# A change to a kernel

A Trainium2 kernel in raw Bass. Each change is traced through the code before it is run; then its result is given, and at the end why.

## The inputs

From the reference program:

~~~python
D_MODEL = 1024
BATCH = 1
SEQ = 1024
DEPTH = 2
GRID_W = 64
D_GROUP = 256
N_GROUPS = 4
D_MIX = N_GROUPS * D_GROUP
HEAD_DIM = 64
CONV_A_WIDTH = 31
CONV_B_WIDTH = 3
SWA_Q_HEADS = D_GROUP // HEAD_DIM
SWA_KV_HEADS = 2
SWA_WINDOW = 128
SWA_BLOCK = 128
NA_HEADS = D_GROUP // HEAD_DIM
NA_KH_MAX = 8
NA_KW = 16
ROPE_THETA = 10000.0
EPS = 1e-6
NEG_INF = -1e30
SPLIT_SIZES = (
    D_GROUP, D_GROUP, D_GROUP,
    D_GROUP, D_GROUP, D_GROUP, D_GROUP,
    SWA_Q_HEADS * HEAD_DIM, SWA_KV_HEADS * HEAD_DIM,
    SWA_KV_HEADS * HEAD_DIM, D_GROUP,
    NA_HEADS * HEAD_DIM, NA_HEADS * HEAD_DIM,
    NA_HEADS * HEAD_DIM, D_GROUP,
)
D_IN = sum(SPLIT_SIZES)
RET_HEADS = 4
RET_QK_DIM = 64
RET_V_DIM = 128
RET_CHUNK = 128
DIFF_HEADS = 4
DIFF_HEAD_DIM = 64
DIFF_V_DIM = 2 * DIFF_HEAD_DIM
Q_BLOCK = 128
FFN_HIDDEN = ((int(math.ceil(8 * D_MODEL / 3)) + 255) // 256) * 256
NORM_EPS = 1e-6
RET_Q_W = RET_HEADS * RET_QK_DIM
RET_V_W = RET_HEADS * RET_V_DIM
def setup_inputs(seed=0):
    out = dict(first_inputs(seed))
    for name, value in second_inputs(seed + 1).items():
        if name != "x":
            out[name + "_2"] = value
    return out
def setup_inputs(seed=0):
    import zlib
    import numpy as np
    out = dict(_drawn_inputs(seed))
    spreads = {}
    factors = {'conv_a_b': 2.81,
     'ln_a_b': 5.202,
     'swa_sink': 8.0,
     'na_rpb': 5.578,
     'ret_norm_2': 5.15,
     'diff_norm_2': 3.987,
     'ffn_norm_2': 2.963,
     'final_norm_2': 2.85}
    for name, (base, spread) in spreads.items():
        noise = np.random.default_rng([zlib.crc32(name.encode()), seed]).standard_normal(out[name].shape)
        drawn = base * np.exp(spread * noise) if base else spread * noise
        out[name] = __import__('jax').numpy.asarray(drawn.astype(out[name].dtype))
    for name, factor in factors.items():
        out[name] = (out[name] * factor).astype(out[name].dtype)
    return out
~~~

## The kernel

This version passes the check below. Parts that the changes do not touch are left out, as marked.

~~~python
from contextlib import ExitStack
import numpy as np
import concourse.bass as bass
from concourse import mybir
F32 = mybir.dt.float32
F32R = mybir.dt.float32r
I32 = mybir.dt.int32
ALU = mybir.AluOpType
ACT = mybir.ActivationFunctionType
P = 128
S = 1024
HALF = 512
D = 1024
KC = D // P
NB = S // P
# ... lines 16 to 109 left out
    def __init__(self, handle, per, before=0, between=0):
        self.handle, self.per, self.before, self.between = handle, per, before, between
    def at(self, stack, l, n):
        base = self.before + (DEPTH * self.per[0] + self.between if stack else 0)
        return l * self.per[stack] + (base + n)
# ... lines 115 to 120 left out
        self.engine, self.handle, self.n = engine, handle, 0
# ... lines 122 to 178 left out
def build(nc, x_in, w_in, w_ffn, par_in, lam_in, rpb_in, c_ident, c_rope, c_gqa, c_na, c_ret, c_alibi, out):
    ctx = ExitStack()
    with ctx:
# ... lines 182 to 224 left out
        prior = small[:, 88:96]
# ... lines 226 to 313 left out
        raw_heads = signal("raw_heads", 0, ad["rounds"])
        head_sq = signal("head_sq", 0, ad["rounds"])
        head_rooted = signal("head_rooted", 0, ad["rounds"] - 1)
        headed = signal("headed", both["rounds"], ad["rounds"])
# ... lines 318 to 347 left out
        pool_step = ctx.enter_context(nc.semaphore("pool_step"))
# ... lines 349 to 524 left out
        def _(pool):
            work = Chain(pool, pool_step)
            def head_root(l, n):
                mean, part = pool_work[:, 0:4], pool_work[:, 4:8]
                pool.wait_ge(head_sq.handle, head_sq.at(1, l, n + 1))
                if n:
                    pool.wait_ge(headed.handle, headed.at(1, l, n))
# ... lines 532 to 696 left out
        def _(pe):
# ... lines 698 to 808 left out
            def attention(stack, l, kind, p0, g0, r0, value, width):
# ... lines 810 to 915 left out
                def weigh_pair(u):
                    n, t = units[u]
                    tiles = tiles_of_round(kind, n)
                    if t == 0 and n >= 1:
                        pe.wait_ge(taken_out.handle, taken_out.at(stack, l, r0 + n))
# ... lines 921 to 935 left out
                def turn_back(n):
                    pe.wait_ge(headed.handle, headed.at(stack, l, r0 + n + 1))
                    if kind == "dif":
                        bank = dif_back_bank(n)
                        bank_free(bank)
                        state["bank"][bank] = (mixed_out, r0 + n + 1)
                    else:
                        bank, count = back_place(n) if kind == "na" else (4, state["p"])
                        pe.wait_ge(biased.handle, biased.at(stack, l, p0 + count))
                        state["back"] = (r0 + n + 1, bank)
# ... lines 946 to 1197 left out
        def _(act):
# ... lines 1199 to 1215 left out
                                   ).then_inc(squared_x.handle, 1)
                    squares(c, post(c), bank=4)
                    if c < 4:
                        split([c])
                act.wait_ge(done.handle, done.at(stack, l, n + KC))
                split([7])
            def take_factor(wait, slot=None, of=slice(5, 7)):
                act.wait_ge(spread_ready.handle, wait)
                to = rfac[:, :] if slot is None else st[:, slot, :]
                act.activation(to, ps[:, of, :], ACT.Copy).then_inc(fac_ready.handle, 1)
            def first_half_diagonal(wait):
                act.wait_ge(root_ready.handle, wait)
                for b in range(NB // 2):
                    last = act.activation(st_r[:, DIAG, b * P:(b + 1) * P], ident, ACT.Identity,
                                          scale=small[:, 8 + b:9 + b])
                last.then_inc(half_diag.handle, 1)
            def take_values(stack, l, k0, to):
                for g in range(2):
                    act.wait_ge(vt_ready.handle, vt_ready.at(stack, l, k0 + g + 1))
                    act.activation(to(g), ps[:, 4 + g, :].rearrange("p (b c) -> p b c", b=4), ACT.Copy
                                   ).then_inc(vt_taken.handle, 1)
            def key_hi(stack, l, kind, c):
                source, hi, _ = key_parts(kind, c)
                act.activation(hi, source, ACT.Copy).then_inc(qk_hi.handle, 1)
            def query_hi(stack, l, kind, n, p0=0):
                if n >= 2:
                    act.wait_ge(scored.handle, scored.at(stack, l, p0 + pieces_before(kind, n - 1)))
                source, hi, _ = query_parts(kind, n)
                act.activation(hi, source, ACT.Copy).then_inc(qk_hi.handle, 1)
            def dif_query_hi(l, n):
                if n >= 2:
                    act.wait_ge(scored.handle, scored.at(1, l, pieces_before("dif", n - 1)))
                act.activation(dif_q_hi[:, n % 2], st[:, 4:8, n * P:(n + 1) * P], ACT.Copy).then_inc(dif_hi.handle, 1)
            def attention(stack, l, kind, p0, g0, r0):
                maps = 2 if kind == "dif" else 1
                units = [(n, t) for n in range(NB) for t in range(4)]
                state = {"g": 0, "p": 0}
                def exps(u):
                    n, t = units[u]
                    tiles = tiles_of_round(kind, n)
                    if t % 2 == 0:
                        state["p"] += 2 * len(pieces_of(kind, tiles))
                    act.wait_ge(biased.handle, biased.at(stack, l, p0 + state["p"] - (1 - t % 2)))
                    e = exp_buffer(kind, u)[:, 0:len(tiles) * P]
                    act.activation(e, e, ACT.Exp, bias=negm[:, n % 2, t:t + 1], scale=-1.0,
                                   accum_out=lsum[:, n % 2, t:t + 1]).then_inc(expd.handle, 1)
                    if kind == "gqa" and t == 3:
                        act.wait_ge(sink_ready.handle, sink_ready.at(stack, l, n + 1))
                        act.activation(esink, comb, ACT.Exp).then_inc(sink_exp.handle, 1)
                def exp_of(u, j):
                    n, t = units[u]
                    m, i = 2 * u + j, 2 * t + j
                    act.wait_ge(biased.handle, biased.at(stack, l, p0 + m + 1))
                    e = exp_buffer(kind, m)[:, 0:(n + 1) * P]
                    act.activation(e, e, ACT.Exp, bias=negm[:, n % 2, i:i + 1], scale=-1.0,
                                   accum_out=lsum[:, n % 2, i:i + 1]).then_inc(expd.handle, 1)
                def groups(u, i):
                    n, t = units[u]
                    for group in groups_of(tiles_of_round(kind, n))[i:i + 1]:
                        g = state["g"]
                        act.wait_ge(turned.handle, turned.at(stack, l, g0 + g + 1))
                        w = len(group) * P
                        act.activation(turned_buffer(kind, g)[:, 0:w], ps[:, turn_bank(kind, i), 0:w], ACT.Copy
                                       ).then_inc(turned_out.handle, 1)
                        state["g"] += 1
                def copy_heads(n):
                    act.wait_ge(weighted.handle, weighted.at(stack, l, r0 + n + 1))
                    if n >= 2:
                        act.wait_ge(headed.handle, headed.at(stack, l, r0 + n - 1))
                    act.activation(raw_buffer(n), ps[:, 7, :], ACT.Copy).then_inc(raw_heads.handle, 1)
                def square_heads(n, heads):
                    act.wait_ge(raw_heads.handle, raw_heads.at(stack, l, n + 1))
                    raw = raw_buffer(n)
                    for t in heads:
                        last = act.activation(unread[:, t * P:(t + 1) * P], raw[:, t * P:(t + 1) * P], ACT.Square,
                                              scale=rinv[:, n % 2, 2 * t:2 * t + 1], accum_out=ssq[:, t:t + 1])
                    if heads[-1] == 3:
                        last.then_inc(head_sq.handle, 1)
                def dif_step(u):
                    if 1 <= u < len(units) + 1:
# ... lines 1296 to 1311 stand in the diff
                            act.activation(st[:, 4:8, n * P:(n + 1) * P], ps[:, dif_back_bank(n), :].rearrange("p (c q) -> p c q", c=4),
                                           ACT.Identity, scale=cur[:, C_DN:C_DN + 1]).then_inc(mixed_out.handle, 1)
                    if u % 4 == 1 and 2 <= u // 4 + 1 < NB:
                        dif_query_hi(l, u // 4 + 1)
                def step(u):
                    if kind == "na" and 2 <= u < len(units) + 2:
                        exps(u - 2)
                    if 3 <= u < len(units) + 3:
                        groups(u - 3, 0)
                        groups(u - 3, 1)
                    if kind == "gqa" and 1 <= u < len(units) + 1:
                        exps(u - 1)
                    if u % 4 == 1 and 2 <= u // 4 + 1 < NB:
                        query_hi(stack, l, kind, u // 4 + 1, p0)
                if kind == "dif":
                    return [lambda u=u: dif_step(u) for u in range(STEPS)]
                return [lambda u=u: step(u) for u in range(STEPS)]
            act.dma_start(par[:, 0:NPAR], par_in).then_inc(par_in_sem.handle, 16)
            for c in range(KC):
                act.dma_start(xt[:, c, :], x_in[c, :, :]).then_inc(x_in_sem[c].handle, 16)
            act.wait_ge(pool_own, 1)
            act.activation(small[:, 96:97], ones[:, 0:1], ACT.Exp)
            act.wait_ge(par_in_sem.handle, 16)
            for c in range(KC):
                act.wait_ge(x_in_sem[c].handle, 16)
                split_hi(0, lambda c: xt[:, c, :], lambda c: par[:, O_FIRST + c:O_FIRST + c + 1], chunks=[c])
            act.dma_start(ident, c_ident).then_inc(const_in.handle, 16)
            for c in range(KC):
                if c >= 3:
                    act.wait_ge(dve_own, c - 2)
                squares(c, bank=4 + 2 * (c % 2))
            act.dma_start(mask_gqa[:, :], c_gqa).then_inc(mask_in.handle, 16)
            act.dma_start(st[:, 6, 0:DEPTH * 4 * HD], lam_in).then_inc(lam_sem.handle, 16)
            for l in range(DEPTH):
                act.wait_ge(cur_ready.handle, cur_ready.at(0, l, 1))
                take_factor(spread_ready.at(0, l, 1), of=slice(4, 6))
                act.dma_start(x_kept, xt[:, KC - KEPT:KC, :]).then_inc(x_put.handle, 16)
                act.dma_start(st[:, 21:23, :], c_rope.rearrange("a p n -> p a n")).then_inc(rope_in.handle, 32)
                for i, slot in enumerate((19, 20, 17)):
                    act.wait_ge(taken.handle, taken.at(0, l, i + 1))
                    for a in range(4):
                        to = 32 * (a ^ 1)
                        act.dma_start(st[to:to + 32, i, :], st[32 * a:32 * a + 32, slot, :]).then_inc(swapped[i].handle, 16)
                if l == 0:
                    act.wait_ge(lam_exp.handle, 1)
                    act.activation(small[:, 4:8], small[:, 0:4], ACT.Exp).then_inc(lam_exp.handle, 1)
                for i in range(2):
                    act.wait_ge(taken.handle, taken.at(0, l, 4 + 2 * i + 1))
                    act.activation(st[:, (9, 11)[i], :], st[:, (9, 11)[i], :], ACT.Tanh, scale=0.5
                                   ).then_inc(tanh_ready.handle, 1)
                    if i == 0:
                        v3 = lambda slot, g: st[:, slot, g * HALF:(g + 1) * HALF].rearrange("p (b c) -> p b c", b=4)
                        take_values(0, l, 0, lambda g: v3(18, g))
                act.wait_ge(roped.handle, roped.at(0, l, 3))
                act.wait_ge(lo_ready.handle, lo_ready.at(0, l, 0))
                act.wait_ge(x_put.handle, x_put.at(0, l, 16))
                key_hi(0, l, "gqa", 0)
                query_hi(0, l, "gqa", 0)
                query_hi(0, l, "gqa", 1)
                steps = attention(0, l, "gqa", 0, 0, 0)
                for n in range(8, 19):
                    if n > 8:
                        for work in share("gqa", steps, n - 9):
                            work()
                    if n < 16:
                        act.wait_ge(taken.handle, taken.at(0, l, n + 1))
                        act.activation(st[:, 10 + n % 2, :], st[:, 8 + n % 2, :], ACT.Tanh, scale=0.5
                                       ).then_inc(tanh_ready.handle, 1)
                act.wait_ge(scored.handle, scored.at(0, l, ag["pieces"]))
                act.dma_start(xt[:, KC - KEPT:KC, :], x_kept).then_inc(x_back.handle, 16)
                raw = rpb_in[bass.ds(l, 1), :, :].rearrange("a g c -> (a g) c")[:, GRID_W - 1:GRID_W - 1 + GRID_W * (SKEW - 1)
                                                                                ].rearrange("g (q s) -> q g s", s=SKEW - 1)
                rows = bias_rows[l]
                for to, of in ((rows[0:64], raw), (rows[64:128, 1:4 * ND], raw[:, 0:4 * ND - 1]),
                               (rows[64:128, 0:1], raw[:, 0:1])):
                    act.dma_start(to, of[:, :, 0:GRID_W]).then_inc(rows_in.handle, 16)
                for c in range(2):
                    act.wait_ge(centred.handle, centred.at(0, l, c + 1))
                    act.activation(st[:, 14 + c, :], st[:, 12 + c, :], ACT.Square).then_inc(lnsq_ready.handle, 1)
                take_factor(spread_ready.at(0, l, 2), slot=10)
# ... lines 1392 to 1670 left out
        def _(dve):
# ... lines 1672 to 1798 left out
            def attention(stack, l, kind, p0, g0, r0, bias, finish):
# ... lines 1800 to 1857 left out
                def heads(n):
# ... lines 1859 to 1873 left out
                    if n >= (1 if kind == "dif" else 2):
                        dve.wait_ge(back.handle, back.at(stack, l, r0 + n - (0 if kind == "dif" else 1)))
                    to = head_buffer(kind, n)[:, 0:4 * width].rearrange("p (t e) -> p t e", t=4)
                    factors = factor.unsqueeze(2).broadcast_to([P, 4, width])
                    if kind == "dif":
                        dve.tensor_tensor(to, raw_buffer(n).rearrange("p (t e) -> p t e", t=4), factors, ALU.mult
                                          ).then_inc(headed.handle, 1)
                    else:
                        dve.tensor_copy(to, factors).then_inc(headed.handle, 1)
                def step(u):
# ... lines 1884 to 1887 left out
                    for n in range(NB):
                        if finish and u == heads_step(kind, n) + 2:
                            dve.wait_ge(back.handle, back.at(stack, l, r0 + n + 1))
                            dve.wait_ge(taken_out.handle, taken_out.at(stack, l, r0 + n + 1))
# ... lines 1892 to 1895 left out
                        if finish and u == heads_step(kind, n) + 1:
                            dve.wait_ge(weighted.handle, weighted.at(stack, l, r0 + n + 1))
# ... lines 1898 to 2570 left out
~~~

## The check

Each version is built for the chip and then run in the instruction-level simulator with its race detector on. The run must end, and the outputs must be finite and agree with the reference within bounds. A version can fail by a data race, a semaphore race, a deadlock, NaN or inf, wrong values, a read of memory that it has not written, or a refusal by the build. The simulator fills memory that was never written with NaN and refuses most reads of bytes that still belong to an earlier tile.

## Change 1, to the kernel above

~~~diff
--- before.py
+++ after.py
@@ -1296,16 +1296,19 @@
                         exp_of(u - 1, 0)
                     if 3 <= u < len(units) + 3:
                         groups(u - 3, 0)
-                    if u % 4 == 0 and 0 <= u // 4 - 2 < NB:
+                    if u % 4 == 0 and 0 <= u // 4 - 2 < NB - 1:
                         square_heads(u // 4 - 2, (0, 1))
                     if 1 <= u < len(units) + 1:
                         exp_of(u - 1, 1)
                     if 3 <= u < len(units) + 3:
                         groups(u - 3, 1)
-                    if u % 4 == 0 and 0 <= u // 4 - 2 < NB:
+                    if u % 4 == 0 and 0 <= u // 4 - 2 < NB - 1:
                         square_heads(u // 4 - 2, (2, 3))
                     if u % 4 == 3 and 0 <= u // 4 - 1 < NB:
                         copy_heads(u // 4 - 1)
+                    if u == 4 * NB + 3:
+                        act.wait_ge(headed.handle, headed.at(stack, l, r0 + NB - 1))
+                        square_heads(NB - 1, range(4))
                     for n in range(NB):
                         if u == heads_step(kind, n) + 2:
                             act.wait_ge(back.handle, back.at(stack, l, n + 1))
~~~

### Trace

1. Hunks.
   - Both `square_heads` guards in `dif_step` go from `< NB` to `< NB - 1`. Round 7 is no longer squared at u = 36.
   - After `copy_heads`, step u = 4*8+3 = 35 gains a wait on `headed` and `square_heads(7, range(4))`.
   - Touched: `ssq`, `unread`, `rinv[:, 1, ...]`, `raw_buffer(7)`, and the semaphores `headed`, `raw_heads`, `head_sq`. No bank or shape changes.

2. Are there still eight increments of `head_sq`? First trip: u = 8 gives n = 0, in parts (0,1) and (2,3). Middle: u = 20 gives n = 3. Last regular: u = 32 gives n = 6. u = 36 gives 7, which is refused by `< 7`. At u = 35 the new call does n = 7, and `range(4)[-1]` is 3, so `last.then_inc(head_sq.handle, 1)` fires once. The total is 7 + 1 = 8, in the order 1 to 8. Step 35 exists, since step 36 was in use before and `copy_heads(7)` runs at u = 35.

3. Is `raw_buffer(7)` written before it is squared? `copy_heads(7)` stands directly above, on the same queue. Queue order alone does not prove completion, but `act.wait_ge(raw_heads.handle, raw_heads.at(stack, l, n + 1))` asks for 8, the increment of that copy. The copy itself waits for `weighted` 8 and `headed` 6.

4. Can the new squares overwrite `ssq` while round 6 still needs it? ACT writes round 6's `ssq` at u = 32. `head_root` on Pool waits for `head_sq` and derives the mean; the factor then reaches DVE `heads(6)`. `headed.at(stack, l, r0 + NB - 1)` is `headed` 7, and rounds count from 0, so increment 7 is that of `heads(6)`. That product uses the factor made from round 6's `ssq`. Its completion therefore follows the read of `ssq`. The count is right: 6 would cover only round 5.

5. Was this wait supplied otherwise at u = 36? The `for n` loop after the copy waits for `back` n + 1 at `heads_step + 2`, and `turn_back(n)` waits for `headed` n + 1. A loop trip for n = 6 at step 35 would have carried it. The squares now precede that loop, and the explicit wait stands in its place. The definition of `heads_step` is left out.

6. Can the wait hang? `headed` 7 needs `head_sq` 7, which is issued at u = 32, before step 35. `heads(6)` for `dif` waits for `back` at r0 + 6, the turn of round 5. That needs `headed` 6, already required by `copy_heads(7)`, and `bank_free`, which looks back to an earlier user of that bank. The last user of that bank before the turn of round 5 is `turn(28, 1)`, and ACT drains it in `groups(28, 1)` at u = 31, before step 35. Nothing in the printed chain for `headed` 7 needs `mixed_out` of round 6 or `head_sq` 8.

7. Do other ACT products get delayed behind the new wait? `exp_of` ends at u = 32, `groups` at u = 34, and `dif_query_hi` ends with round 7 at u = 25. `copy_heads(7)` precedes the wait. Only the `mixed_out` loop follows it. Round 6's `mixed_out` needs `back` 7, hence `headed` 7 in any case. If round 5's drain were in this step, `headed` 7 would still ask only for `back` 6, which is posted by PE before that drain.

8. Is `rinv[:, 1, 2t]` ready a step earlier? Its writer is in omitted DVE lines. ACT reaches u = 36 from u = 35 without any exp or group wait in either version; only the `mixed_out` loop lay between, and its possible `back` 7 leads to `headed` 7, now waited for. `weighted` 8 also follows the DVE work on round 7's weights. No cover is visibly lost.

9. Could `headed` be met by two different increments? Increment 8 is that of `heads(7)`, whose factor needs `head_sq` 8, posted only after this wait. So the value stands at 7 when it passes. `head_rooted` has `rounds - 1` increments, suggesting the last root is taken elsewhere; either consumer still starts from `head_sq` 8.

10. `unread` is a dump written by ACT `Square` in the same slices as before. Operands, dtypes and the `accum_out` form are unchanged, so the build has nothing new to refuse. Any alias of `unread` is not printed.

11. Weighing. The riskiest access is the early write of `ssq` for round 7 against Pool's read for round 6; `act.wait_ge(headed.handle, headed.at(stack, l, r0 + NB - 1))` closes it. The next risk is a cycle through the omitted `heads_step` and bank choice, and the printed chain shows none. The forecast is a pass with the same values.

Verdict before the run: it passes the check (chance of passing: 83 in 100).

### Result

The version passed the check. It also gave the right result on a Trainium2 chip.

## Why change 1 passed

A near version failed with a data race:

~~~text
RaceCondition: Single-core race (core 0)
WRITE(small_63) without proper synchronization with prior op READ(small_63) which is Pool instruction #436, but this WRITE is only synchronized with Pool instructions through #435.
Prior Instruction I-1522 :  PL TensorScalarPtr wait:S[headed]>=38 out=[dt.float32@pool_work_177_set:[[8, 128], [1, 4]]] in=[dt.float32@small_63_set+76:[[112, 128], [1, 4]], 0.0078125, 0.000001] op0=AluOpType.mult reverse0=False op1=AluOpType.add reverse1=False apply_transpose=False is_tensor_scalar_addr=False is_scalar_tensor_tensor=False is_tensor_tensor_scan=False negate_second_output=False  update:S[pool_step]++1
[cut]
~~~

From that version to this one:

~~~diff
--- before.py
+++ after.py
@@ -1308,4 +1308,5 @@
                         copy_heads(u // 4 - 1)
                     if u == 4 * NB + 3:
+                        act.wait_ge(headed.handle, headed.at(stack, l, r0 + NB - 1))
                         square_heads(NB - 1, range(4))
                     for n in range(NB):
~~~

The change squares round 7 at u = 35, ahead of the `mixed_out` loop whose waits previously stood before that work. Each `square_heads` writes the same `ssq` through `accum_out=ssq[:, t:t + 1]`, so round 7's write must follow Pool's read of round 6's sums. The wait inside `square_heads` is on `raw_heads` and says nothing about Pool.

The added `act.wait_ge(headed.handle, headed.at(stack, l, r0 + NB - 1))` closes this. It asks for the seventh `headed`, which DVE posts for round 6 after using the factor that likely comes from Pool's root.

The near version lacks only that line. Its message names the Pool instruction waiting for `headed` >= 38, reading four columns of `small_63` into `pool_work`. With 16 rounds in each of the two layers before, 38 is 32 + 6, the wait of `head_root` for n = 6 in layer 0. The write was ordered only through Pool #435, one short of the reader #436. The message does not print the writer; likely it is round 7's `Square` with its accumulator output.

The rule comes from the message: a write needs synchronization with the prior read. Before the change, the `back` waits of the loop likely gave that order, since `turn_back(6)` first waits for `headed` 7.

The trace in hindsight. The forecast was right. Step 4 decided it: it named Pool's read of round 6's `ssq` and showed that `headed` 7, not 6, covers it. The near version's message confirms round 6's reader on Pool; it does not print the writer, but the one added line that cures the race fits round 7's squares.



Steps 5 and 6 rested on the left-out `heads_step` and `dif_back_bank`. Step 8 rested on the unprinted writer of `rinv`, and step 4 on the unprinted link from Pool's root to DVE's factor. The pass settles for the simulator that there is no cycle and that `rinv` is ordered. The chip run separately gave the right result.

To carry over. When work that overwrites a shared accumulator column is moved ahead of a loop containing waits, check which of those waits ordered the previous round's reader on another engine, and that an explicit wait with the right count replaces it.
